# A change to a kernel

A Trainium2 kernel in Tile. Each change is traced through the code before it is run; then its result is given, and at the end why.

## The inputs

From the reference program:

~~~python
D_MODEL = 1024
BATCH = 1
SEQ = 1024
DEPTH = 1
GRID_W = 64
CTX_LEN = 256
N_MIXERS = 3
NORM_EPS = 1e-6
MOD_CHUNKS = 6
SHORT_CONV_WIDTH = 4
SHORT_CONV_PAD = (2, 1)
LRU_WIDTH = 1280
LRU_BLOCKS = 10
LRU_BLOCK = LRU_WIDTH // LRU_BLOCKS
RG_C = 8.0
HGRN_HEAD_DIM = 128
HGRN_HEADS = D_MODEL // HGRN_HEAD_DIM
HGRN_CHUNK = 32
SSD_INNER = 2 * D_MODEL
SSD_HEAD_DIM = 64
SSD_HEADS = SSD_INNER // SSD_HEAD_DIM
SSD_GROUPS = 8
SSD_HPG = SSD_HEADS // SSD_GROUPS
SSD_STATE = 128
SSD_BC = SSD_GROUPS * SSD_STATE
SSD_CONV_DIM = SSD_INNER + 2 * SSD_BC
SSD_CHUNK = 64
FFN_HIDDEN = 2816
FFN_CONV = 3
kernel_name = 'hybrid_rglru_hgrn2_ssd_convffn_dit'
~~~

The reference program's inputs, by name, type and shape:

~~~text
x: float32 [1, 1024, 1024]
c: float32 [1, 1024]
ctx: float32 [1, 256, 1024]
c_ctx: float32 [1024]
mod_w: float32 [1, 1024, 6144]
mod_b: float32 [1, 6144]
ffn_w_up: float32 [1, 1024, 5632]
ffn_conv_w: float32 [1, 3, 3, 5632]
ffn_conv_b: float32 [1, 5632]
ffn_w_down: float32 [1, 2816, 1024]
lru_w_in: float32 [1, 1024, 2560]
lru_conv_w: float32 [1, 4, 1280]
lru_conv_b: float32 [1, 1280]
lru_gate_w: float32 [1, 2, 2, 10, 128, 128]
lru_gate_b: float32 [1, 2, 2, 10, 128]
lru_lambda: float32 [1, 2, 1280]
lru_w_out: float32 [1, 1280, 1024]
hgrn_lb_logits: float32 [1, 2, 1024]
hgrn_w_in: float32 [0, 1024, 5120]
hgrn_norm_w: float32 [0, 128]
hgrn_w_out: float32 [0, 1024, 1024]
ssd_w_in: float32 [0, 1024, 6208]
ssd_conv_w: float32 [0, 4, 4096]
ssd_conv_b: float32 [0, 4096]
ssd_dt_bias: float32 [0, 2, 32]
ssd_a_log: float32 [0, 2, 32]
ssd_d: float32 [0, 32]
ssd_norm_w: float32 [0, 2048]
ssd_w_out: float32 [0, 2048, 1024]
final_norm_w: float32 [1024]
~~~

## The kernel

This version passes the check below.

~~~python
from contextlib import ExitStack
import numpy as np
import concourse.bacc as bacc
import concourse.bass as bass
import concourse.tile as tile
from concourse import mybir
from concourse.masks import make_identity
from concourse._compat import with_exitstack
F32 = mybir.dt.float32
F32R = mybir.dt.float32r
AF = mybir.ActivationFunctionType
ALU = mybir.AluOpType
ENG = mybir.EngineType
PSUM = bass.MemoryType.PSUM
NOSYNC = mybir.DependencyInfo(mybir.DependencyClass.NoSync, mybir.DependencyReason.DATA)
P = 128
D = 1024
KD = D // P
CTX = 256
LAT = 1024
NTOK = CTX + LAT
LRU = 1280
NCH = LRU // P
FH = 2816
NF = FH // P
EPS = 1e-6
GW = 64
ROWS = LAT // GW
CHUNKS = ((0, 512), (512, 512), (1024, 256))
ON_PE = {(0, 0), (1, 0)} | {(k, 1) for k in (0, 1, 2, 4, 6)}
REP = 16
AHEAD_PE = 2
AHEAD_DVE = 2
YLAG = 4
LO_DVE = {6, 7}
XSPLIT = ((0, 512), (512, 1024), (1024, NTOK))
XLO_POOL = {1}
HS_POOL = 8
GROUPS = tuple((j, j + 1) for j in range(0, NF, 2))
DOWN_LAST = {40: 3, 41: 1, 42: 2, 43: 3}
ON_ACT = {(9, 0), (9, 1)}
GL_POOL = set(range(2, 20))
SPLIT = 704
C_CW = 0
C_CB = C_CW + 4 * NCH
C_GB = C_CB + NCH
C_LAM = C_GB + 4 * NCH
C_FW = C_LAM + 2 * NCH
C_FB = C_FW + 9 * 2 * NF
C_MB = C_FB + 2 * NF
C_C = C_MB + 6 * KD
NPAR = C_C + 2 * KD
@with_exitstack
def tile_kernel(ctx: ExitStack, tc: tile.TileContext, x, cx, par, mod_b, mod1, mod2, wyx, gw, w_out, w_up, w_down, fw, out):
    nc = tc.nc
    V, S, G, T = nc.vector, nc.scalar, nc.gpsimd, nc.tensor
    act = S.activation
    load = nc.sync.dma_start
    last = [None]
    def ordered(ins):
        if last[0] is not None:
            tc.add_manual_dep(ins.ins, last[0], NOSYNC, reason="table sets")
        last[0] = ins.ins.name
        return ins
    def pool(name, bufs=1, side=None, **kw):
        return tc.alloc_tile_pool(name=name, bufs=bufs, side=side, reuse_waits="tile", **kw)
    def lo_part(eng, lo, src, hi):
        eng.tensor_tensor(lo, src, hi.bitcast(F32), op=ALU.subtract)
    def mm(o, w, r, start, stop):
        T.matmul(o, w, r, start=start, stop=stop)
    const = ctx.enter_context(tc.tile_pool(name="const", bufs=1))
    ident = const.tile([P, P], F32, name="ident")
    make_identity(nc, ident)
    ones = const.tile([P, P], F32, name="ones")
    V.memset(ones, 1.0)
    pr = const.tile([P, NPAR], F32, name="pr")
    load(pr, par)
    silu_c = const.tile([P, KD, 2], F32, name="silu_c")
    V.tensor_scalar(pr[:, C_MB + KD:C_MB + 2 * KD], pr[:, C_MB + KD:C_MB + 2 * KD], 1.0, None, op0=ALU.add)
    md1 = const.tile([P, KD, 2, 2], F32, name="md1")
    eps = const.tile([P, 1], F32, name="eps")
    V.memset(eps, EPS)
    stat = const.tile([P, 4, 26], F32, name="stat")
    def newton(rs, sd, nv, between=lambda: None):
        V.reciprocal(rs, sd)
        between()
        if rs.shape[1] == 1:
            V.scalar_tensor_tensor(sd, rs, rs, nv, op0=ALU.mult, op1=ALU.mult)
        else:
            V.tensor_tensor(sd, rs, rs, op=ALU.mult)
            V.tensor_tensor(sd, sd, nv, op=ALU.mult)
        V.scalar_tensor_tensor(rs, sd, 1.5, rs, op0=ALU.add, op1=ALU.mult)
    def rstd_of(n, srcs, junks, between=lambda: None):
        m = len(srcs)
        ss, nv, sd, rs = (stat[:, i, n:n + m] for i in range(4))
        for i, (src, junk) in enumerate(zip(srcs, junks)):
            act(junk, src, AF.Square, accum_out=ss[:, i:i + 1])
        ordered(act(sd, ss, AF.Sqrt, bias=eps, scale=1.0 / D))
        V.tensor_scalar(nv, ss, -0.5 / D, -0.5 * EPS, op0=ALU.mult, op1=ALU.add)
        newton(rs, sd, nv, between)
        return [rs[:, i:i + 1] for i in range(m)]
    dr = ctx.enter_context(tc.tile_pool(name="dr", bufs=1, space=bass.MemoryType.DRAM))
    gp = pool("gp", side="right")
    g1 = gp.tile([P, D], F32, name="g1")
    g2 = gp.tile([P, D], F32, name="g2")
    rp = pool("rp", side="right")
    sh2 = rp.tile([P, D], F32, name="sh2")
    sc2 = rp.tile([P, D], F32, name="sc2")
    hp = pool("h", side="right")
    hh = [hp.tile([P, NTOK], F32R, name=f"hh{k}") for k in range(KD)]
    hl = [hp.tile([P, NTOK], F32R, name=f"hl{k}") for k in range(KD)]
    wp = pool("w")
    ps_x = pool("ps_x", side="right", space=PSUM)
    ps_b = pool("ps_b", bufs=5, space=PSUM)
    def bank():
        return ps_b.tile([P, 512], F32, tag="pb", name="pb")
    def split(raw, lo_eng):
        wh = wp.tile([P, KD, P], F32R, tag="wh", name="wh", bufs=3)
        wl = wp.tile([P, KD, P], F32R, tag="wl", name="wl", bufs=3)
        S.copy(wh, raw)
        lo_part(lo_eng, wl, raw, wh)
        return wh, wl
    def load_weight(n):
        raw = wp.tile([P, KD, P], F32, tag="raw", name="raw", bufs=2)
        load(raw, wyx[n].rearrange("p (k m) -> p k m", k=KD))
        return raw
    def weight(n, lo_eng):
        return split(load_weight(n), lo_eng)
    def k_step_late(outs, spans, w, k):
        wh, wl = w
        for i, (ws, hs) in enumerate(((wh, hh), (wl, hh), (wh, hl))):
            for o, (a, n) in zip(outs, spans):
                mm(o, ws[:, k], hs[k][:, a:a + n], k == 0 and i == 0, k == KD - 1 and i == 2)
    def k_step(outs, spans, w, k):
        wh, wl = w
        for o, (a, n) in zip(outs, spans):
            mm(o, wh[:, k], hh[k][:, a:a + n], k == 0, False)
            mm(o, wh[:, k], hl[k][:, a:a + n], False, False)
        for o, (a, n) in zip(outs, spans):
            mm(o, wl[:, k], hh[k][:, a:a + n], False, k == KD - 1)
    YS = ((CTX, 512), (CTX + 512, 512))
    def x_outs():
        xp = ps_x.tile([P, 1536], F32, tag="xp", name="xp")
        return xp, [xp[:, a:a + n] for a, n in CHUNKS]
    p0 = pool("p0")
    xT = p0.tile([P, KD, NTOK], F32, name="xT")
    def head_load(src):
        t = p0.tile([P, D], F32, tag="ld", name="ld", bufs=8)
        load(t, src)
        return t
    def x_load(i):
        return head_load(cx[i * P:(i + 1) * P] if i < 2 else x[(i - 2) * P:(i - 1) * P])
    def mod_load(k):
        return [head_load(mod1[k, :, s * D:(s + 1) * D]) for s in range(2)]
    def mod_b1(k, s):
        return pr[:, C_MB + s * KD + k:C_MB + s * KD + k + 1]
    def mod_pe(k):
        for s in range(2):
            if (k, s) in ON_PE:
                i = 2 * k + s
                pm = pm_all[:, 2 * REP * i:2 * REP * (i + 1)]
                for kk in range(KD):
                    mm(pm.rearrange("p (r v) -> p r v", v=2), mr[k][s][:, kk * P:(kk + 1) * P], silu_c[:, kk].unsqueeze(1).to_broadcast([P, REP, 2]), kk == 0, kk == KD - 1)
                pms[k, s] = pm
    def mod_dve(k):
        for s in range(2):
            if (k, s) not in ON_PE:
                for v, row in enumerate((sh2, sc2)):
                    V.scalar_tensor_tensor(hl[KD - 1][:, :D], mr[k][s], 1.0, row, op0=ALU.mult, op1=ALU.mult, accum_out=md1[:, k, s, v:v + 1])
                V.tensor_scalar(md1[:, k, s], md1[:, k, s], mod_b1(k, s), None, op0=ALU.add)
    def modulate(k):
        for s in range(2):
            if (k, s) in ON_PE:
                act(md1[:, k, s], pms.pop((k, s))[:, :2], AF.Identity, bias=mod_b1(k, s))
        hf = xT[:, k]
        for v, t in ((1, slice(0, CTX)), (0, slice(CTX, NTOK))):
            act(hf[:, t], hf[:, t], AF.Identity, bias=md1[:, k, 0, v:v + 1], scale=md1[:, k, 1, v:v + 1])
        last[0] = S.copy(hh[k], hf).ins.name
        lo_part(V if k in LO_DVE else G, hl[k], hf, hh[k])
    def evac(p):
        for j, pts in zip((2 * p, 2 * p + 1), tps.pop(p)):
            for q, pt in enumerate(pts):
                o, pv = xT[:, 4 * q:4 * q + 4, j * P:(j + 1) * P], pt.rearrange("p (a b) -> p a b", a=4)
                (V.tensor_copy if j % 2 or q else S.copy)(o, pv)
                yield
    mr, pms, tps = {}, {}, {}
    def mod_start(k):
        mod_dve(k)
        mod_pe(k)
    with tc.manual_schedule(engines={ENG.PE, ENG.DVE, ENG.Activation}):
        act(silu_c, pr[:, C_C:].rearrange("p (t k) -> p k t", t=2), AF.Silu)
        act(stat[:, 0, :1], eps, AF.Sqrt)
        xts = [x_load(j) for j in range(4)]
        bp, _ = x_outs()
        bcs = [bp[:, :512], bp[:, 512:1024], bp[:, 1024:], bank()]
        for i, pb in enumerate(bcs):
            v, q = divmod(i, 2)
            for k in range(4):
                dg = xT[:, i, k * P:(k + 1) * P]
                V.tensor_scalar(dg, ident, silu_c[:, 4 * q + k, v:v + 1], None, op0=ALU.mult)
                mm(pb[:, k * P:(k + 1) * P], ones, dg, True, True)
        pm_all = bank()
        for p in range(5):
            js = (2 * p, 2 * p + 1)
            ev = evac(p - 1) if p else iter(())
            rss = rstd_of(2 * p, xts[2 * p:2 * p + 2], [(hh[j] if j < KD else hl[j - KD])[:, :D] for j in js], lambda: next(ev, None))
            tps[p] = []
            for a in range(2):
                if (p, a) == (4, 0):
                    mod_pe(0)
                xt = xts[2 * p + a]
                if a:
                    G.tensor_tensor(xt, xt, rss[a].to_broadcast([P, D]), op=ALU.mult)
                else:
                    V.tensor_scalar(xt, xt, rss[a], None, op0=ALU.mult)
                pts = [bank(), bank()]
                for k in range(KD):
                    T.transpose(pts[k // 4][:, k % 4 * P:(k % 4 + 1) * P], xt[:, k * P:(k + 1) * P], ident)
                tps[p].append(pts)
                next(ev, None)
            for _ in ev:
                pass
            if p == 1:
                for i, pb in enumerate(bcs):
                    (S.copy if i < 2 else V.tensor_copy)((sh2, sc2)[i // 2][:, i % 2 * 512:i % 2 * 512 + 512], pb)
            if p < 3:
                xts += [x_load(2 * p + j) for j in (4, 5)]
            if p == 2:
                w_x = load_weight(NCH)
            if p >= 2:
                mr[p - 2] = mod_load(p - 2)
        w_y = load_weight(0)
        mr.update((k, mod_load(k)) for k in range(3, KD))
        for _ in evac(4):
            pass
        n_pe, n_dve = 1, 0
        w_x = split(w_x, G)
        def mods_to(a, b):
            nonlocal n_pe, n_dve
            while n_dve < min(a, KD):
                mod_dve(n_dve)
                n_dve += 1
            while n_pe < min(b, KD):
                mod_pe(n_pe)
                n_pe += 1
        mods_to(1, 1)
        modulate(0)
        mods_to(1 + AHEAD_DVE, 2)
        xp, xo0 = x_outs()
        y0 = [bank(), bank()]
        for k in range(KD + YLAG):
            if k == 0:
                w_y = split(w_y, G)
            if k + 1 < KD:
                modulate(k + 1)
            mods_to(k + 2 + AHEAD_DVE, k + 2 + AHEAD_PE)
            if k < KD:
                k_step_late(xo0, CHUNKS, w_x, k)
            if k >= YLAG:
                k_step(y0, YS, w_y, k - YLAG)
    NL = 2 * NCH
    lam = pr[:, C_LAM:C_LAM + NL]
    sp = const.tile([P, 6, NL], F32, name="sp")
    ordered(act(sp[:, 0], lam, AF.Abs))
    ordered(act(sp[:, 0], sp[:, 0], AF.Exp, scale=-1.0))
    V.tensor_scalar(sp[:, 1], sp[:, 0], 2.0, None, op0=ALU.add)
    V.reciprocal(sp[:, 1], sp[:, 1])
    V.tensor_tensor(sp[:, 1], sp[:, 1], sp[:, 0], op=ALU.mult)
    V.tensor_tensor(sp[:, 2], sp[:, 1], sp[:, 1], op=ALU.mult)
    V.memset(sp[:, 3], 1.0 / 19.0)
    for n in (17, 15, 13, 11, 9, 7, 5, 3, 1):
        V.tensor_tensor(sp[:, 3], sp[:, 3], sp[:, 2], op=ALU.mult)
        V.tensor_scalar(sp[:, 3], sp[:, 3], 1.0 / n, None, op0=ALU.add)
    V.scalar_tensor_tensor(sp[:, 3], sp[:, 3], 2.0, sp[:, 1], op0=ALU.mult, op1=ALU.mult)
    V.tensor_scalar(sp[:, 0], lam, -1.0, 0.0, op0=ALU.mult, op1=ALU.max)
    V.tensor_tensor(sp[:, 3], sp[:, 3], sp[:, 0], op=ALU.add)
    V.tensor_scalar(sp[:, 4], sp[:, 3], -8.0, None, op0=ALU.mult)
    V.tensor_scalar(sp[:, 5], sp[:, 3], 4.0, None, op0=ALU.mult)
    p0.release()
    gwp = pool("gwp")
    wk = pool("wk")
    mp = pool("mp")
    def mod_part(cols):
        acc = mp.tile([P, 512], F32, tag="macc", name="macc", bufs=2)
        G.memset(acc, 0.0)
        load(acc[0:1], mod_b[:, cols + 2 * D:cols + 2 * D + 512])
        for kk in range(KD):
            r = mp.tile([P, 512], F32, tag="mraw", name="mraw", bufs=3)
            load(r, mod2[kk * P:(kk + 1) * P, cols:cols + 512])
            V.scalar_tensor_tensor(acc, r, silu_c[:, kk, 0:1], acc, op0=ALU.mult, op1=ALU.add)
        return acc
    def mod_row(dst, cols, add):
        acc = mod_part(cols)
        pb = bank()
        mm(pb, ones, acc, True, True)
        V.tensor_scalar(dst[:, cols % D:cols % D + 512], pb, add, None, op0=ALU.add)
    mods = [lambda n=n, c=c: mod_row((g1, sh2, sc2, g2)[n], n * D + c, float(n == 2)) for n in range(4) for c in (0, 512)]
    rgd = dr.tile([NCH - 2, P, LAT], F32, name="rgd")
    rgd2 = [dr.tile([P, LAT], F32, name=f"rgd{t}") for t in (NCH - 2, NCH - 1)]
    def gate_weight(t):
        raw = wp.tile([P, 4, P], F32, tag="raw", name="raw", bufs=2)
        load(raw, gw[t].rearrange("p (k m) -> p k m", k=4))
        wh = gwp.tile([P, 4, P], F32R, tag="gh", name="gwh")
        wl = gwp.tile([P, 4, P], F32R, tag="gl", name="gwl")
        S.copy(wh, raw)
        lo_part(G, wl, raw, wh)
        return wh, wl
    def y_done(yb):
        gy = wk.tile([P, LAT], F32, tag="gy", name="gy", bufs=2)
        for q in range(2):
            ordered(act(gy[:, q * 512:(q + 1) * 512], yb[q], AF.Gelu_apprx_tanh))
        return gy
    def y_mm(w):
        yb = [bank(), bank()]
        for q in range(2):
            for k in range(KD):
                k_step(yb[q:q + 1], YS[q:q + 1], w, k)
        return yb
    def conv(t, xp):
        cw = [pr[:, C_CW + t * 4 + i:C_CW + t * 4 + i + 1] for i in range(4)]
        cb = pr[:, C_CB + t:C_CB + t + 1]
        xc = wk.tile([P, NTOK], F32, tag="xc", name="xc")
        act(xc, xp[:, :NTOK], AF.Identity, bias=cb, scale=cw[2])
        for tap in (0, 1, 3):
            s = tap - 2
            for a, b in ((0, CTX), (CTX, NTOK)):
                oa, ob = max(a, a - s), min(b, b - s)
                V.scalar_tensor_tensor(xc[:, oa:ob], xp[:, oa + s:ob + s], cw[tap], xc[:, oa:ob], op0=ALU.mult, op1=ALU.add)
        xh = wk.tile([P, NTOK], F32R, tag="xh", name="xh")
        xl = wk.tile([P, NTOK], F32R, tag="xl", name="xl")
        for i, (a, b) in enumerate(XSPLIT):
            S.copy(xh[:, a:b], xc[:, a:b])
            lo_part(G if i in XLO_POOL else V, xl[:, a:b], xc[:, a:b], xh[:, a:b])
        return xc, xh, xl
    sigs = []
    def gates(t, xc, xh, xl, wh, wl):
        sigs.clear()
        r_t, i_t = {}, {}
        for d in range(2):
            for g in range(2):
                j = 2 * d + g
                gb = pr[:, C_GB + j * NCH + t:C_GB + j * NCH + t + 1]
                dst = wk.tile([P, NTOK], F32, tag="rb"[g], name="rb"[g], bufs=2)
                (r_t, i_t)[g][d] = dst
                bs = [bank() for _ in CHUNKS]
                for b, (a, n) in zip(bs, CHUNKS):
                    mm(b[:, :n], wh[:, j], xh[:, a:a + n], True, False)
                    mm(b[:, :n], wh[:, j], xl[:, a:a + n], False, False)
                    mm(b[:, :n], wl[:, j], xh[:, a:a + n], False, True)
                for b, (a, n) in zip(bs, CHUNKS):
                    o = dst[:, a:a + n] if g == 0 else b[:, :n]
                    sigs.append(ordered(act(o, b[:, :n], AF.Sigmoid, bias=gb)).ins.name)
                    if g:
                        V.tensor_tensor(dst[:, a:a + n], b[:, :n], xc[:, a:a + n], op=ALU.mult)
        return r_t, i_t
    def recur(t, r_t, i_t, gy):
        a_t = {}
        for d in range(2):
            c = d * NCH + t
            a_t[d] = wk.tile([P, NTOK], F32, tag="a", name="a", bufs=2)
            ordered(act(a_t[d], r_t[d], AF.Exp, scale=sp[:, 4, c:c + 1]))
            ordered(act(r_t[d], r_t[d], AF.Tanh, scale=sp[:, 5, c:c + 1]))
        for d in range(2):
            ordered(act(r_t[d], r_t[d], AF.Sqrt))
            V.scalar_tensor_tensor(r_t[d], a_t[d], 1.0, r_t[d], op0=ALU.add, op1=ALU.mult)
            V.tensor_tensor(i_t[d], i_t[d], r_t[d], op=ALU.mult)
            at, bt = a_t[d], i_t[d]
            if d == 0:
                V.tensor_tensor_scan(at, at, bt, 0.0, op0=ALU.mult, op1=ALU.add)
            else:
                V.tensor_tensor_scan(at[:, CTX - 1::-1], at[:, CTX - 1::-1], bt[:, CTX - 1::-1], 0.0, op0=ALU.mult, op1=ALU.add)
                V.tensor_tensor_scan(at[:, NTOK - 1:CTX - 1:-1], at[:, NTOK - 1:CTX - 1:-1], bt[:, NTOK - 1:CTX - 1:-1], at[:, 0:1], op0=ALU.mult, op1=ALU.add)
        hs = wk.tile([P, LAT], F32, tag="hs", name="hs", bufs=2)
        V.tensor_tensor(hs, a_t[0][:, CTX:], a_t[1][:, CTX:], op=ALU.add)
        (G if t < HS_POOL else V).tensor_tensor(hs, hs, gy, op=ALU.mult)
        load(rgd[t] if t < NCH - 2 else rgd2[t - NCH + 2], hs)
        return hs
    wpairs = {}
    def wo_pair(pl, c, m, after=None, lo=G):
        raw = wp.tile([P, 2, 512], F32, tag="raw", name="wor", bufs=2)
        load(raw, w_out[2 * m * P:(2 * m + 2) * P, c * 512:(c + 1) * 512].rearrange("(k p) n -> p k n", p=P))
        wh = pl.tile([P, 2, 512], F32R, tag="wh", name="woh", bufs=3)
        wl = pl.tile([P, 2, 512], F32R, tag="wl", name="wol", bufs=3)
        ins = S.copy(wh, raw)
        if after:
            tc.add_manual_dep(ins.ins, after, NOSYNC, reason="keep the gates first")
        lo_part(lo, wl, raw, wh)
        wpairs[c, m] = wh, wl
    def rg_part(i, c, hi):
        pl = op0 if c == 0 and i % 4 >= 2 else op
        gh = pl.tile([P, NCH, P], F32R, tag="rgh", name="rgh", bufs=2)
        gl = pl.tile([P, NCH, P], F32R, tag="rgl", name="rgl", bufs=2)
        raw = pl.tile([P, NCH - 2, P], F32, tag="rgr", name="rgr")
        cols = slice(i * P, (i + 1) * P)
        load(raw, rgd[:, :, cols].rearrange("t p n -> p t n"))
        hi(gh[:, :NCH - 2], raw)
        lo_part(V, gl[:, :NCH - 2], raw, gh[:, :NCH - 2])
        m = 1 + c
        r2 = op.tile([P, 2, P], F32, tag="rg2", name="rg2", bufs=2)
        for j in range(m):
            load(r2[:, j], rgd2[j][:, cols])
        S.copy(gh[:, NCH - 2:NCH - 2 + m], r2[:, :m])
        lo_part(V, gl[:, NCH - 2:NCH - 2 + m], r2[:, :m], gh[:, NCH - 2:NCH - 2 + m])
        return gh, gl
    wg = gate_weight(0)
    wx = weight(NCH + 1, G)
    xs = conv(0, xp)
    gy = y_done(y0)
    wy = weight(1, G)
    for t in range(NCH):
        r_t, i_t = gates(t, *xs, *wg)
        if t < NCH - 1:
            wg = gate_weight(t + 1)
            xp, xo = x_outs()
            for k in range(KD):
                k_step(xo, CHUNKS, wx, k)
            if t < NCH - 2:
                wx = weight(NCH + t + 2, G)
            xs = conv(t + 1, xp)
            recur(t, r_t, i_t, gy)
            yb = y_mm(wy)
            if t < NCH - 2:
                wy = weight(t + 2, G)
            gy = y_done(yb)
            if t == NCH - 2:
                for m in range(2):
                    wo_pair(wp, 0, m)
        else:
            mp.release()
            hp.release()
            op = pool("op", side="right")
            op0 = pool("op0", side="right")
            rg_first = [rg_part(0, 0, V.tensor_copy)]
            for m in range(2, 5):
                wo_pair(op, 0, m, sigs[3 * m - 2])
            hs = recur(t, r_t, i_t, gy)
            rg_first += [rg_part(i, 0, V.tensor_copy) for i in range(1, 4)]
        if 0 < t <= len(mods):
            mods[t - 1]()
    ps_x.release()
    r9h = op0.tile([P, LAT], F32R, name="r9h")
    r9l = op0.tile([P, LAT], F32R, name="r9l")
    S.copy(r9h, hs)
    lo_part(V, r9l, hs, r9h)
    wo_pair(wp, 1, 0)
    wk.release()
    gwp.release()
    x1p = pool("x1")
    x1 = [x1p.tile([P, D], F32, name=f"x1_{i}") for i in range(KD)]
    def weight_up(n):
        raw = wp.tile([P, KD, P], F32, tag="raw", name="raw", bufs=2)
        load(raw, w_up[n].rearrange("p (k m) -> p k m", k=KD))
        return split(raw, G)
    tiles = [n for j in range(NF) for n in (j, NF + j)]
    wu = {}
    us = {}
    def up_psum(pos):
        return (ps_u2 if pos % 3 == 2 else ps_u).tile([P, LAT], F32, tag="u", name="u")
    def up_k(pos, u, q, k):
        wh, wl = wu[tiles[pos]]
        o, s = u[:, q * 512:(q + 1) * 512], slice(q * 512, (q + 1) * 512)
        mm(o, wh[:, k], h2h[:, k, s], k == 0, False)
        mm(o, wh[:, k], h2l[:, k, s], False, False)
        mm(o, wl[:, k], h2h[:, k, s], False, k == KD - 1)
    for c in range(2):
        cs = slice(c * 512, (c + 1) * 512)
        if c:
            op0.release()
            ps_b.release()
            ps_d = pool("ps_d", bufs=2, space=PSUM)
            ps_u = pool("ps_u", bufs=2, space=PSUM)
            ps_t = pool("ps_t", bufs=2, side="right", space=PSUM)
            h2p = pool("h2")
            h2h = h2p.tile([P, KD, LAT], F32R, name="h2h")
            h2l = h2p.tile([P, KD, LAT], F32R, name="h2l")
        for i in range(KD):
            if c == 0:
                load(x1[i], x[i * P:(i + 1) * P])
            rgs = rg_first[i] if c == 0 and i < 4 else rg_part(i, c, S.copy)
            pb = ps_d.tile([P, 512], F32, tag="pd", name="pd") if c else bank()
            for k in range(NCH):
                wh, wl = wpairs[c, k // 2]
                if c == 0 and k == NCH - 1:
                    gh, gl = (r[:, i * P:(i + 1) * P] for r in (r9h, r9l))
                else:
                    gh, gl = (r[:, k] for r in rgs)
                mm(pb, gh, wh[:, k % 2], k == 0, False)
                mm(pb, gl, wh[:, k % 2], False, False)
                mm(pb, gh, wl[:, k % 2], False, k == NCH - 1)
            V.tensor_tensor(pb, pb, g1[:, cs], op=ALU.mult)
            V.tensor_tensor(x1[i][:, cs], pb, x1[i][:, cs], op=ALU.add)
            if c == 0:
                continue
            if i == KD - 1:
                wu[tiles[1]] = weight_up(tiles[1])
                for p in range(2):
                    us[p] = up_psum(p)
                    for k in range(KD):
                        up_k(p, us[p], 0, k)
            xn = op.tile([P, D], F32, tag="xn", name="xn", bufs=2)
            rs, = rstd_of(10 + i, [x1[i]], [xn])
            V.scalar_tensor_tensor(xn, x1[i], rs, sc2, op0=ALU.mult, op1=ALU.mult)
            V.tensor_tensor(xn, xn, sh2, op=ALU.add)
            for q in range(2):
                pt = ps_t.tile([P, 512], F32, tag="pt", name="pt")
                for j in range(4):
                    k = 4 * q + j
                    T.transpose(pt[:, j * P:(j + 1) * P], xn[:, k * P:(k + 1) * P], ident)
                pv = pt.rearrange("p (k n) -> p k n", k=4)
                oh, ol = (t[:, 4 * q:4 * q + 4, i * P:(i + 1) * P] for t in (h2h, h2l))
                S.copy(oh, pv)
                lo_part(V, ol, pv, oh)
        if c == 0:
            for m in range(1, 5):
                wo_pair(wp if m == 1 else op, 1, m, None, V)
            wu[tiles[0]] = weight_up(tiles[0])
    for p in range(2):
        for k in range(KD):
            up_k(p, us[p], 1, k)
    op.release()
    rp.release()
    ps_t.release()
    ps_u2 = pool("ps_u2", side="right", space=PSUM)
    fp = pool("fp", side="right")
    TAPS = [(dy, dx) for dy in (-1, 0, 1) for dx in (-1, 0, 1) if (dy, dx) != (0, 0)]
    def conv2d(pos):
        n = tiles[pos]
        u = us.pop(pos)
        acc = fp.tile([P, LAT], F32, tag="acc", name="acc", bufs=3)
        def w(dy, dx):
            c = C_FW + (3 * (dy + 1) + dx + 1) * 2 * NF + n
            return pr[:, c:c + 1]
        act(acc, u, AF.Identity, bias=pr[:, C_FB + n:C_FB + n + 1], scale=w(0, 0))
        uv = u.rearrange("p (a b) -> p a b", b=GW)
        av = acc.rearrange("p (a b) -> p a b", b=GW)
        for dy, dx in TAPS:
            r0, r1 = max(0, -dy), ROWS - max(0, dy)
            c0, c1 = max(0, -dx), GW - max(0, dx)
            o = av[:, r0:r1, c0:c1]
            V.scalar_tensor_tensor(o, uv[:, r0 + dy:r1 + dy, c0 + dx:c1 + dx], w(dy, dx), o, op0=ALU.mult, op1=ALU.add)
        return acc
    gs, ws = {}, {}
    def down_weight(j, c):
        pl, n, tags = (fp, 512, ("dr", "dh", "dl")) if c is not None else (wp, D, ("raw", "wh", "wl"))
        cs = slice(c * 512, (c + 1) * 512) if c is not None else slice(0, D)
        raw, wh, wl = (pl.tile([P, n], dt, tag=tag, name=tag, bufs=nb)
                       for tag, dt, nb in zip(tags, (F32, F32R, F32R), (2, 4, 4) if c is not None else (2, 3, 3)))
        load(raw, w_down[j * P:(j + 1) * P, cs])
        G.tensor_tensor(raw, raw, g2[:, cs], op=ALU.mult)
        S.copy(wh, raw)
        lo_part(G, wl, raw, wh)
        for q in range(2) if c is None else (c,):
            o = q * 512 if c is None else 0
            ws[j, q] = wh[:, o:o + 512], wl[:, o:o + 512]
    def down(group, i, c, idle_act=False):
        pd = ps_d.tile([P, 512], F32, tag="pd", name="pd")
        ts = slice(i * P, (i + 1) * P)
        for m, j in enumerate(group):
            (wh, wl), (gh, gl) = ws[j, c], gs[j]
            mm(pd, gh[:, ts], wh, m == 0, False)
            mm(pd, gl[:, ts], wh, False, False)
            mm(pd, gh[:, ts], wl, False, m == len(group) - 1)
        xs = x1[i][:, c * 512:(c + 1) * 512]
        if idle_act:
            t = fp.tile([P, 512], F32, tag="dr", name="dt", bufs=2)
            S.copy(t, pd)
            G.tensor_tensor(xs, t, xs, op=ALU.add)
        else:
            V.tensor_tensor(xs, pd, xs, op=ALU.add)
    def prepare(g, c):
        return lambda: [down_weight(j, c) for j in GROUPS[g]]
    NG = len(GROUPS)
    todo = [(0, prepare(0, 0)), (0, prepare(0, 1))]
    for g in range(NG - 1):
        for c in range(2):
            todo += [(1, lambda g=g, i=i, c=c: down(GROUPS[g], i, c, (g, c) in ON_ACT)) for i in range(KD)]
            if g + 1 < NG - 1:
                todo.append((0, prepare(g + 1, c)))
    todo.reverse()
    def down_step(n):
        while n and todo:
            is_product, f = todo.pop()
            f()
            n -= is_product
    for pos in range(len(tiles)):
        n_down = 0 if pos < 5 else DOWN_LAST.get(pos, 4)
        if pos == 4:
            down_step(0)
        if pos > 1:
            us[pos] = up_psum(pos)
            for q in range(2):
                for k in range(KD):
                    up_k(pos, us[pos], q, k)
                    if k % 4 == 3 and n_down:
                        down_step(1)
                        n_down -= 1
        wu.pop(tiles[pos])
        if pos + 2 < len(tiles):
            wu[tiles[pos + 2]] = weight_up(tiles[pos + 2])
        else:
            down_weight(GROUPS[-1][pos + 2 - len(tiles)], None)
        acc = conv2d(pos)
        if pos % 2 == 0:
            aa = acc
        else:
            ordered(act(aa, aa, AF.Silu))
            V.tensor_tensor(aa, aa, acc, op=ALU.mult)
            gh = fp.tile([P, LAT], F32R, tag="gh", name="gh", bufs=4)
            gl = fp.tile([P, LAT], F32R, tag="gl", name="gl", bufs=4)
            S.copy(gh, aa)
            lo_part(G if pos // 2 in GL_POOL else V, gl, aa, gh)
            gs[pos // 2] = gh, gl
    down_step(len(todo))
    fwb = g1
    load(fwb, fw.to_broadcast([P, D]))
    for i in range(KD):
        o = fp.tile([P, D], F32, tag="acc", name="o", bufs=3)
        ss, nv, sd, rs = (stat[:, j, 18 + i:19 + i] for j in range(4))
        for c, part in enumerate((ss, sd)):
            cs = slice(c * 512, (c + 1) * 512)
            down(GROUPS[-1], i, c)
            act(o[:, cs], x1[i][:, cs], AF.Square, accum_out=part)
            if (i, c) != (KD - 1, 1):
                G.tensor_tensor(x1[i][:, cs], x1[i][:, cs], fwb[:, cs], op=ALU.mult)
            if c == 0:
                V.tensor_scalar(nv, ss, -0.5 / D, -0.5 * EPS, op0=ALU.mult, op1=ALU.add)
                V.tensor_scalar(ss, ss, 1.0 / D, EPS, op0=ALU.mult, op1=ALU.add)
        ordered(act(rs, sd, AF.Sqrt, bias=ss, scale=1.0 / D))
        V.scalar_tensor_tensor(nv, sd, -0.5 / D, nv, op0=ALU.mult, op1=ALU.add)
        newton(sd, rs, nv)
        rs = sd
        rows = out[i * P:(i + 1) * P]
        if i < KD - 1:
            V.tensor_scalar(o[:, :SPLIT], x1[i][:, :SPLIT], rs, None, op0=ALU.mult)
            S.mul(o[:, SPLIT:], x1[i][:, SPLIT:], rs)
            load(rows, o)
        else:
            S.mul(o[:, :512], x1[i][:, :512], rs)
            S.dma_start(rows[:, :512], o[:, :512])
            V.scalar_tensor_tensor(o[:, 512:], x1[i][:, 512:], rs, fwb[:, 512:], op0=ALU.mult, op1=ALU.mult)
            load(rows[:, 512:], o[:, 512:])
    for pl in (fp, gp, h2p, x1p, wp):
        pl.release()
    for pl in (ps_u2, ps_u, ps_d):
        pl.release()
def kernel(*, x, c, ctx, c_ctx, mod_w, mod_b, ffn_w_up, ffn_conv_w, ffn_conv_b, ffn_w_down, lru_w_in, lru_conv_w,
           lru_conv_b, lru_gate_w, lru_gate_b, lru_lambda, lru_w_out, final_norm_w, **unused):
    def cols(a):
        return np.asarray(a).reshape(-1, P).T
    def tiles(w):
        n = w.shape[1] // P
        return np.ascontiguousarray(w.reshape(KD, P, n, P).transpose(2, 1, 0, 3).reshape(n, P, KD * P))
    from concourse.bass_utils import run_bass_kernel_spmd
    arr = np.asarray
    mod_w = arr(mod_w)[0]
    par = np.concatenate([
        cols(arr(lru_conv_w)[0].reshape(4, NCH, P).transpose(1, 0, 2)),
        cols(lru_conv_b), cols(lru_gate_b), cols(lru_lambda), cols(ffn_conv_w), cols(ffn_conv_b), cols(mod_b),
        cols(c), cols(c_ctx)], axis=1)
    assert par.shape == (P, NPAR)
    mod1 = np.empty((KD, P, 2, D), np.float32)
    for k in range(KD):
        for s in range(2):
            w = mod_w[:, s * D + k * P:s * D + (k + 1) * P]
            mod1[k, :, s] = w.reshape(KD, P, P).transpose(1, 0, 2).reshape(P, D) if (k, s) in ON_PE else w.T
    gate = arr(lru_gate_w)[0].reshape(4, NCH, P, P).transpose(1, 2, 0, 3).reshape(NCH, P, 4 * P)
    ins = {
        "x": arr(x)[0], "cx": arr(ctx)[0], "par": par, "mod_b": arr(mod_b),
        "mod1": mod1.reshape(KD, P, 2 * D), "mod2": mod_w[:, 2 * D:],
        "wyx": tiles(arr(lru_w_in)[0]), "gw": gate, "w_out": arr(lru_w_out)[0], "w_up": tiles(arr(ffn_w_up)[0]),
        "w_down": arr(ffn_w_down)[0], "fw": arr(final_norm_w).reshape(1, D),
    }
    ins = {k: np.ascontiguousarray(v) for k, v in ins.items()}
    nc = bacc.Bacc("TRN2", target_bir_lowering=False, num_devices=1)
    aps = {k: nc.dram_tensor(f"{k}_dram", v.shape, mybir.dt.from_np(v.dtype), kind="ExternalInput").ap() for k, v in ins.items()}
    out = nc.dram_tensor("out_0_dram", (LAT, D), F32, kind="ExternalOutput").ap()
    with tile.TileContext(nc) as tc:
        tile_kernel(tc, *[aps[k] for k in ins], out)
    nc.finalize()
    r = run_bass_kernel_spmd(nc, [{f"{k}_dram": v for k, v in ins.items()}], core_ids=[0])
    return r.results[0]["out_0_dram"].reshape(1, LAT, D)
~~~

## The check

Each version is built for the chip and then run in the instruction-level simulator with its race detector on. The run must end, and the outputs must be finite and agree with the reference within bounds. A version can fail by a data race, a semaphore race, a deadlock, NaN or inf, wrong values, a read of memory that it has not written, or a refusal by the build. The simulator fills memory that was never written with NaN and refuses most reads of bytes that still belong to an earlier tile. Tile gives a tile its slot at its first write; tiles of one tag take their slots in the order in which the code first writes them, while other ready work may be reordered; a deadlock over slots is found when the kernel is built. The race detector takes semaphore waits and drains, with what follows from them, as order. Queue order serves between TensorE's matmuls and transposes, except in the row-tile case below; on another engine it does not order a compute instruction's write after an earlier compute instruction's read, whatever the distance. It also counts as data races, when nothing orders them, two engines on one PSUM bank and 32-partition quadrant, reads included; two matmuls from different row tiles of one tiling mode into one bank and quadrant; and two Pool instructions in which different Q7 cores both read or both write the same 16 partitions, the cores being counted from each operand's start partition. A wait on an engine's compute instruction covers its earlier compute instructions. Most reads of SBUF or PSUM bytes last written under another tensor's name are refused, padding included.

## Change 1, to the kernel above

~~~diff
--- before.py
+++ after.py
@@ -258,24 +258,6 @@
                 k_step_late(xo0, CHUNKS, w_x, k)
             if k >= YLAG:
                 k_step(y0, YS, w_y, k - YLAG)
-    NL = 2 * NCH
-    lam = pr[:, C_LAM:C_LAM + NL]
-    sp = const.tile([P, 6, NL], F32, name="sp")
-    ordered(act(sp[:, 0], lam, AF.Abs))
-    ordered(act(sp[:, 0], sp[:, 0], AF.Exp, scale=-1.0))
-    V.tensor_scalar(sp[:, 1], sp[:, 0], 2.0, None, op0=ALU.add)
-    V.reciprocal(sp[:, 1], sp[:, 1])
-    V.tensor_tensor(sp[:, 1], sp[:, 1], sp[:, 0], op=ALU.mult)
-    V.tensor_tensor(sp[:, 2], sp[:, 1], sp[:, 1], op=ALU.mult)
-    V.memset(sp[:, 3], 1.0 / 19.0)
-    for n in (17, 15, 13, 11, 9, 7, 5, 3, 1):
-        V.tensor_tensor(sp[:, 3], sp[:, 3], sp[:, 2], op=ALU.mult)
-        V.tensor_scalar(sp[:, 3], sp[:, 3], 1.0 / n, None, op0=ALU.add)
-    V.scalar_tensor_tensor(sp[:, 3], sp[:, 3], 2.0, sp[:, 1], op0=ALU.mult, op1=ALU.mult)
-    V.tensor_scalar(sp[:, 0], lam, -1.0, 0.0, op0=ALU.mult, op1=ALU.max)
-    V.tensor_tensor(sp[:, 3], sp[:, 3], sp[:, 0], op=ALU.add)
-    V.tensor_scalar(sp[:, 4], sp[:, 3], -8.0, None, op0=ALU.mult)
-    V.tensor_scalar(sp[:, 5], sp[:, 3], 4.0, None, op0=ALU.mult)
     p0.release()
     gwp = pool("gwp")
     wk = pool("wk")
@@ -289,12 +271,14 @@
             load(r, mod2[kk * P:(kk + 1) * P, cols:cols + 512])
             V.scalar_tensor_tensor(acc, r, silu_c[:, kk, 0:1], acc, op0=ALU.mult, op1=ALU.add)
         return acc
-    def mod_row(dst, cols, add):
-        acc = mod_part(cols)
+    def mod_sum(acc):
         pb = bank()
         mm(pb, ones, acc, True, True)
-        V.tensor_scalar(dst[:, cols % D:cols % D + 512], pb, add, None, op0=ALU.add)
-    mods = [lambda n=n, c=c: mod_row((g1, sh2, sc2, g2)[n], n * D + c, float(n == 2)) for n in range(4) for c in (0, 512)]
+        return pb
+    def mod_done(n, c, pb):
+        dst = (g1, sh2, sc2, g2)[n]
+        V.tensor_scalar(dst[:, c:c + 512], pb, float(n == 2), None, op0=ALU.add)
+    mods = [(n, c) for n in range(4) for c in (0, 512)]
     rgd = dr.tile([NCH - 2, P, LAT], F32, name="rgd")
     rgd2 = [dr.tile([P, LAT], F32, name=f"rgd{t}") for t in (NCH - 2, NCH - 1)]
     def gate_weight(t):
@@ -310,22 +294,20 @@
         for q in range(2):
             ordered(act(gy[:, q * 512:(q + 1) * 512], yb[q], AF.Gelu_apprx_tanh))
         return gy
-    def y_mm(w):
-        yb = [bank(), bank()]
-        for q in range(2):
-            for k in range(KD):
-                k_step(yb[q:q + 1], YS[q:q + 1], w, k)
-        return yb
-    def conv(t, xp):
-        cw = [pr[:, C_CW + t * 4 + i:C_CW + t * 4 + i + 1] for i in range(4)]
-        cb = pr[:, C_CB + t:C_CB + t + 1]
+    def y_half(yb, q, w):
+        for k in range(KD):
+            k_step(yb[q:q + 1], YS[q:q + 1], w, k)
+    def conv_centre(t, xp):
         xc = wk.tile([P, NTOK], F32, tag="xc", name="xc")
-        act(xc, xp[:, :NTOK], AF.Identity, bias=cb, scale=cw[2])
+        act(xc, xp[:, :NTOK], AF.Identity, bias=pr[:, C_CB + t:C_CB + t + 1], scale=pr[:, C_CW + t * 4 + 2:C_CW + t * 4 + 3])
+        return xc
+    def conv_taps(t, xp, xc):
         for tap in (0, 1, 3):
             s = tap - 2
             for a, b in ((0, CTX), (CTX, NTOK)):
                 oa, ob = max(a, a - s), min(b, b - s)
-                V.scalar_tensor_tensor(xc[:, oa:ob], xp[:, oa + s:ob + s], cw[tap], xc[:, oa:ob], op0=ALU.mult, op1=ALU.add)
+                V.scalar_tensor_tensor(xc[:, oa:ob], xp[:, oa + s:ob + s], pr[:, C_CW + t * 4 + tap:C_CW + t * 4 + tap + 1], xc[:, oa:ob], op0=ALU.mult, op1=ALU.add)
+    def conv_split(xc):
         xh = wk.tile([P, NTOK], F32R, tag="xh", name="xh")
         xl = wk.tile([P, NTOK], F32R, tag="xl", name="xl")
         for i, (a, b) in enumerate(XSPLIT):
@@ -333,48 +315,48 @@
             lo_part(G if i in XLO_POOL else V, xl[:, a:b], xc[:, a:b], xh[:, a:b])
         return xc, xh, xl
     sigs = []
-    def gates(t, xc, xh, xl, wh, wl):
-        sigs.clear()
-        r_t, i_t = {}, {}
-        for d in range(2):
-            for g in range(2):
-                j = 2 * d + g
-                gb = pr[:, C_GB + j * NCH + t:C_GB + j * NCH + t + 1]
-                dst = wk.tile([P, NTOK], F32, tag="rb"[g], name="rb"[g], bufs=2)
-                (r_t, i_t)[g][d] = dst
-                bs = [bank() for _ in CHUNKS]
-                for b, (a, n) in zip(bs, CHUNKS):
-                    mm(b[:, :n], wh[:, j], xh[:, a:a + n], True, False)
-                    mm(b[:, :n], wh[:, j], xl[:, a:a + n], False, False)
-                    mm(b[:, :n], wl[:, j], xh[:, a:a + n], False, True)
-                for b, (a, n) in zip(bs, CHUNKS):
-                    o = dst[:, a:a + n] if g == 0 else b[:, :n]
-                    sigs.append(ordered(act(o, b[:, :n], AF.Sigmoid, bias=gb)).ins.name)
-                    if g:
-                        V.tensor_tensor(dst[:, a:a + n], b[:, :n], xc[:, a:a + n], op=ALU.mult)
-        return r_t, i_t
-    def recur(t, r_t, i_t, gy):
-        a_t = {}
-        for d in range(2):
-            c = d * NCH + t
-            a_t[d] = wk.tile([P, NTOK], F32, tag="a", name="a", bufs=2)
-            ordered(act(a_t[d], r_t[d], AF.Exp, scale=sp[:, 4, c:c + 1]))
-            ordered(act(r_t[d], r_t[d], AF.Tanh, scale=sp[:, 5, c:c + 1]))
-        for d in range(2):
-            ordered(act(r_t[d], r_t[d], AF.Sqrt))
-            V.scalar_tensor_tensor(r_t[d], a_t[d], 1.0, r_t[d], op0=ALU.add, op1=ALU.mult)
-            V.tensor_tensor(i_t[d], i_t[d], r_t[d], op=ALU.mult)
-            at, bt = a_t[d], i_t[d]
-            if d == 0:
-                V.tensor_tensor_scan(at, at, bt, 0.0, op0=ALU.mult, op1=ALU.add)
-            else:
-                V.tensor_tensor_scan(at[:, CTX - 1::-1], at[:, CTX - 1::-1], bt[:, CTX - 1::-1], 0.0, op0=ALU.mult, op1=ALU.add)
-                V.tensor_tensor_scan(at[:, NTOK - 1:CTX - 1:-1], at[:, NTOK - 1:CTX - 1:-1], bt[:, NTOK - 1:CTX - 1:-1], at[:, 0:1], op0=ALU.mult, op1=ALU.add)
+    def gate_mm(xs, w, d, g):
+        _, xh, xl = xs
+        wh, wl = w
+        j = 2 * d + g
+        bs = [bank() for _ in CHUNKS]
+        for b, (a, n) in zip(bs, CHUNKS):
+            mm(b[:, :n], wh[:, j], xh[:, a:a + n], True, False)
+            mm(b[:, :n], wh[:, j], xl[:, a:a + n], False, False)
+            mm(b[:, :n], wl[:, j], xh[:, a:a + n], False, True)
+        return bs
+    def gate_sig(t, d, g, bs):
+        j = 2 * d + g
+        gb = pr[:, C_GB + j * NCH + t:C_GB + j * NCH + t + 1]
+        dst = wk.tile([P, NTOK], F32, tag="rb"[g], name="rb"[g], bufs=2)
+        for b, (a, n) in zip(bs, CHUNKS):
+            o = dst[:, a:a + n] if g == 0 else b[:, :n]
+            sigs.append(ordered(act(o, b[:, :n], AF.Sigmoid, bias=gb)).ins.name)
+        return dst
+    def gate_mul(dst, bs, xc):
+        for b, (a, n) in zip(bs, CHUNKS):
+            V.tensor_tensor(dst[:, a:a + n], b[:, :n], xc[:, a:a + n], op=ALU.mult)
+    def decay(t, d, r):
+        c = d * NCH + t
+        a = wk.tile([P, NTOK], F32, tag="a", name="a", bufs=2)
+        ordered(act(a, r, AF.Exp, scale=sp[:, 4, c:c + 1]))
+        ordered(act(r, r, AF.Tanh, scale=sp[:, 5, c:c + 1]))
+        return a
+    def recur(d, a, r, b):
+        V.scalar_tensor_tensor(r, a, 1.0, r, op0=ALU.add, op1=ALU.mult)
+        V.tensor_tensor(b, b, r, op=ALU.mult)
+        if d == 0:
+            V.tensor_tensor_scan(a, a, b, 0.0, op0=ALU.mult, op1=ALU.add)
+        else:
+            V.tensor_tensor_scan(a[:, CTX - 1::-1], a[:, CTX - 1::-1], b[:, CTX - 1::-1], 0.0, op0=ALU.mult, op1=ALU.add)
+            V.tensor_tensor_scan(a[:, NTOK - 1:CTX - 1:-1], a[:, NTOK - 1:CTX - 1:-1], b[:, NTOK - 1:CTX - 1:-1], a[:, 0:1], op0=ALU.mult, op1=ALU.add)
+    def both(t, a_t):
         hs = wk.tile([P, LAT], F32, tag="hs", name="hs", bufs=2)
         V.tensor_tensor(hs, a_t[0][:, CTX:], a_t[1][:, CTX:], op=ALU.add)
+        return hs
+    def gated(t, hs, gy):
         (G if t < HS_POOL else V).tensor_tensor(hs, hs, gy, op=ALU.mult)
         load(rgd[t] if t < NCH - 2 else rgd2[t - NCH + 2], hs)
-        return hs
     wpairs = {}
     def wo_pair(pl, c, m, after=None, lo=G):
         raw = wp.tile([P, 2, 512], F32, tag="raw", name="wor", bufs=2)
@@ -402,41 +384,118 @@
         S.copy(gh[:, NCH - 2:NCH - 2 + m], r2[:, :m])
         lo_part(V, gl[:, NCH - 2:NCH - 2 + m], r2[:, :m], gh[:, NCH - 2:NCH - 2 + m])
         return gh, gl
-    wg = gate_weight(0)
-    wx = weight(NCH + 1, G)
-    xs = conv(0, xp)
-    gy = y_done(y0)
-    wy = weight(1, G)
-    for t in range(NCH):
-        r_t, i_t = gates(t, *xs, *wg)
-        if t < NCH - 1:
-            wg = gate_weight(t + 1)
+    NL = 2 * NCH
+    lam = pr[:, C_LAM:C_LAM + NL]
+    sp = const.tile([P, 6, NL], F32, name="sp")
+    def softplus_lambda():
+        ordered(act(sp[:, 0], lam, AF.Abs))
+        ordered(act(sp[:, 0], sp[:, 0], AF.Exp, scale=-1.0))
+        V.tensor_scalar(sp[:, 1], sp[:, 0], 2.0, None, op0=ALU.add)
+        V.reciprocal(sp[:, 1], sp[:, 1])
+        V.tensor_tensor(sp[:, 1], sp[:, 1], sp[:, 0], op=ALU.mult)
+        V.tensor_tensor(sp[:, 2], sp[:, 1], sp[:, 1], op=ALU.mult)
+        V.memset(sp[:, 3], 1.0 / 19.0)
+        for n in (17, 15, 13, 11, 9, 7, 5, 3, 1):
+            V.tensor_tensor(sp[:, 3], sp[:, 3], sp[:, 2], op=ALU.mult)
+            V.tensor_scalar(sp[:, 3], sp[:, 3], 1.0 / n, None, op0=ALU.add)
+        V.scalar_tensor_tensor(sp[:, 3], sp[:, 3], 2.0, sp[:, 1], op0=ALU.mult, op1=ALU.mult)
+        V.tensor_scalar(sp[:, 0], lam, -1.0, 0.0, op0=ALU.mult, op1=ALU.max)
+        V.tensor_tensor(sp[:, 3], sp[:, 3], sp[:, 0], op=ALU.add)
+        V.tensor_scalar(sp[:, 4], sp[:, 3], -8.0, None, op0=ALU.mult)
+        V.tensor_scalar(sp[:, 5], sp[:, 3], 4.0, None, op0=ALU.mult)
+    with tc.manual_schedule(engines={ENG.PE, ENG.DVE, ENG.Activation, ENG.Pool}):
+        xc = conv_centre(0, xp)
+        wg = gate_weight(0)
+        wx = weight(NCH + 1, G)
+        conv_taps(0, xp, xc)
+        xs = conv_split(xc)
+        gy = y_done(y0)
+        softplus_lambda()
+        prev = None
+        macc = None
+        def gate(d, g):
+            bs = gate_mm(xs, wg, d, g)
+            (r_t, b_t)[g][d] = dst = gate_sig(t, d, g, bs)
+            return dst, bs
+        for t in range(NCH - 1):
+            r_t, b_t = {}, {}
             xp, xo = x_outs()
-            for k in range(KD):
-                k_step(xo, CHUNKS, wx, k)
+            ks = iter(range(KD))
+            def x_steps(n):
+                for _ in range(n):
+                    k_step(xo, CHUNKS, wx, next(ks))
+            gate(0, 0)
+            x_steps(1)
+            if prev:
+                recur(0, prev[1][0], prev[2][0], prev[3][0])
+            i0 = gate(0, 1)
+            gate_mul(*i0, xs[0])
+            if prev:
+                recur(1, prev[1][1], prev[2][1], prev[3][1])
+                hs = both(prev[0], prev[1])
+            wy = weight(t + 1, G)
+            x_steps(2)
+            wg_next = gate_weight(t + 1)
+            gate(1, 0)
             if t < NCH - 2:
-                wx = weight(NCH + t + 2, G)
-            xs = conv(t + 1, xp)
-            recur(t, r_t, i_t, gy)
-            yb = y_mm(wy)
+                wx_next = weight(NCH + t + 2, G)
+            x_steps(1)
+            i1 = gate(1, 1)
+            gate_mul(*i1, xs[0])
+            if prev:
+                gated(prev[0], hs, prev[4])
+            if 0 < t <= len(mods):
+                macc = mod_part(mods[t - 1][0] * D + mods[t - 1][1])
+            x_steps(4)
+            a_t = {0: decay(t, 0, r_t[0])}
+            xc = conv_centre(t + 1, xp)
+            a_t[1] = decay(t, 1, r_t[1])
+            for d in range(2):
+                ordered(act(r_t[d], r_t[d], AF.Sqrt))
+            conv_taps(t + 1, xp, xc)
+            yb = [bank(), bank()]
+            y_half(yb, 0, wy)
+            pm = mod_sum(macc) if macc is not None else None
+            y_half(yb, 1, wy)
+            xs = conv_split(xc)
+            gy_next = y_done(yb)
+            if pm is not None:
+                mod_done(*mods[t - 1], pm)
+                macc = None
+            wg = wg_next
             if t < NCH - 2:
-                wy = weight(t + 2, G)
-            gy = y_done(yb)
-            if t == NCH - 2:
-                for m in range(2):
-                    wo_pair(wp, 0, m)
-        else:
-            mp.release()
-            hp.release()
-            op = pool("op", side="right")
-            op0 = pool("op0", side="right")
-            rg_first = [rg_part(0, 0, V.tensor_copy)]
-            for m in range(2, 5):
-                wo_pair(op, 0, m, sigs[3 * m - 2])
-            hs = recur(t, r_t, i_t, gy)
-            rg_first += [rg_part(i, 0, V.tensor_copy) for i in range(1, 4)]
-        if 0 < t <= len(mods):
-            mods[t - 1]()
+                wx = wx_next
+            prev = t, a_t, r_t, b_t, gy
+            gy = gy_next
+        t = NCH - 1
+        r_t, b_t = {}, {}
+        gate(0, 0)
+        recur(0, prev[1][0], prev[2][0], prev[3][0])
+        i0 = gate(0, 1)
+        gate_mul(*i0, xs[0])
+        recur(1, prev[1][1], prev[2][1], prev[3][1])
+        hs = both(prev[0], prev[1])
+        gate(1, 0)
+        i1 = gate(1, 1)
+        gated(prev[0], hs, prev[4])
+        gate_mul(*i1, xs[0])
+    for m in range(2):
+        wo_pair(wp, 0, m)
+    mp.release()
+    hp.release()
+    op = pool("op", side="right")
+    op0 = pool("op0", side="right")
+    rg_first = [rg_part(0, 0, V.tensor_copy)]
+    for m in range(2, 5):
+        wo_pair(op, 0, m, sigs[-1])
+    a_t = [decay(t, d, r_t[d]) for d in range(2)]
+    for d in range(2):
+        ordered(act(r_t[d], r_t[d], AF.Sqrt))
+    for d in range(2):
+        recur(d, a_t[d], r_t[d], b_t[d])
+    hs = both(t, a_t)
+    gated(t, hs, gy)
+    rg_first += [rg_part(i, 0, V.tensor_copy) for i in range(1, 4)]
     ps_x.release()
     r9h = op0.tile([P, LAT], F32R, name="r9h")
     r9l = op0.tile([P, LAT], F32R, name="r9l")
~~~

### Trace

1. The diff, hunk by hunk.
 - The `sp` block leaves its place before `p0.release()`. It returns later as `softplus_lambda()`, with the tile still from `const`.
 - `mod_row` becomes `mod_part`, `mod_sum` (one `pb` bank) and `mod_done`. `mods` becomes a list of pairs.
 - `y_mm` becomes `y_half`. `conv` becomes `conv_centre`, `conv_taps` and `conv_split` (tags `xc`, `xh`, `xl`).
 - `gates` becomes `gate_mm` (3 banks), `gate_sig` (tags `r`/`b`) and `gate_mul`. `recur` becomes `decay`, `recur`, `both` and `gated` (tags `a`, `hs`).
 - The main loop is software pipelined, with the recurrence one trip late. It sits in `tc.manual_schedule(engines={PE, DVE, Activation, Pool})`.
 - The last trip is peeled. `wo_pair`, the pool releases and `rg_part` follow it.

2. `sp`. `softplus_lambda()` writes columns 0 to 5 before the loop. The first reader is `decay(0, 0, ...)` with `sp[:, 4, c:c + 1]`. Both carry the same name, and each write precedes its read in the code, so Tile makes the dependency. The `lam` bytes come from `load(pr, par)`. The move is sound.

3. What does the manual region fix? Each named engine keeps the code's order on its own queue. It cannot be one order across engines. In the passing head at p = 1, `bcs[3]` and four transposed banks fill the five of `ps_b`, and `between()` evacuates one before the transposes. The second of the two new banks needs an evacuation written later in the code, and that kernel builds. So a slot may wait on a later-written reader on another engine. It fails only if the waits close a ring.

4. Tag `r`, bufs=2, trip t ≥ 1. `gate(0, 0)` has ACT write `r_{t,0}`, while `r_{t-1,0}` is still read by `recur(0, prev...)`, written later on DVE. Does that ring? DVE's work before that `recur` is `conv_split` and `mod_done` of trip t-1, whose ACT and PE sources come before this sigmoid. `recur(0)` needs `a` and the Sqrt result, also from trip t-1. ACT just stalls until `V.tensor_tensor(b, b, r, ...)` ends. There is no ring here.

5. Tag `b`, bufs=2. The first write of `b_{t,0}` is in `gate_mul`, after `recur(0)` on DVE. `b_{t,1}` comes after `recur(1)`. Tag `a`: `decay(t, 0)` follows `both(prev)`. Tag `gy`: at `y_done(yb)` the live tiles are gy_t and gy_{t+1}, since gy_{t-1} was consumed by `gated` earlier. Two slots suffice in each case.

6. Tag `wh`/`wl` in `wp`, bufs=3. In trip 0 the order is w_x, w_y, wx(11), then wy(1) and wx(12). wy(1) takes w_x's slot, whose matmuls ended in the head, and wx(12) takes w_y's. In trip 4, wy takes the slot of the wx used up in trip 3. Three are live: wx, wy and wx_next. This closes.

7. Tags `gh`/`gl`. The unchanged lines are `gwp = pool("gwp")`, with `def pool(name, bufs=1, ...)`, and `wh = gwp.tile([P, 4, P], F32R, tag="gh", name="gwh")` with no `bufs=`. There is one slot. The old loop called `gate_weight(t + 1)` after `gates(t, ...)` had written all four gates. The new loop has:
 - `wg_next = gate_weight(t + 1)`
 - `gate(1, 0)`
 - `x_steps(1)`
 - `i1 = gate(1, 1)`

 Both later gates read the current `wg`, namely `wh[:, 2]` and `wh[:, 3]`. So `S.copy(wh, raw)` inside `gate_weight(t + 1)` may first write the slot only after the matmuls of `gate(1, 1)` have read the old tile.

8. Is that wait harmless, as in step 4? The ACT queue in trip 0 runs: Sigmoid(0,0) x3, Sigmoid(0,1) x3, copy for wy(1), the copy of `gwh` for trip 1, Sigmoid(1,0) x3, copy for wx(12), Sigmoid(1,1) x3. ACT is in the manual set, so Sigmoid(1,0) cannot go ahead of the `gwh` copy.

9. PE side, trip 0. `ps_b` has `bufs=5`, each one bank, and `gate_mm` takes `bs = [bank() for _ in CHUNKS]`, 3 banks. Gate (0,0)'s banks come free at its sigmoids, and gate (0,1)'s at `gate_mul(*i0, xs[0])` on DVE. Neither depends on the copy. Gate (1,0) writes 3 banks, which are read only by Sigmoid(1,0), behind the copy. The most that can be free for gate (1,1) is 5 - 3 = 2. Its third chunk, 256 columns at 1024, needs a third bank.

10. The ring:
 - the ACT `gwh` copy waits for the last matmuls of gate (1,1), third chunk, which read `wh[:, 3]` of the old tile;
 - those matmuls wait for a `pb` slot, which only Sigmoid(1,0) can free;
 - Sigmoid(1,0) waits behind the `gwh` copy on ACT.

 Could another `pb` tile supply the bank? y0's two banks are freed by `y_done(y0)` before the loop and already count among the five. No mod or y bank is open at that point. `xp` lives in `ps_x` and gives nothing to `ps_b`. Each trip repeats this, and trip 0 already closes the ring. Even if one program order across engines held, the copy would still stand before the readers it waits for.

11. The Pool side has a similar wait. `lo_part(G, wl, raw, wh)` for `gl` reads the new `wh`, so it stands behind the same copy. It only adds another victim of the ring.

12. Remaining places, briefly.
 - Trip 8's `mods[t - 1]` is mods[7], the last, and `macc` stays None in trip 0, so the indices hold.
 - `mod_sum` takes one bank while yb holds two, so 3 of 5.
 - `xp` is first written after the previous `conv_taps`, in DVE order before it, so its single slot is free.
 - The gate products run on DVE, so Pool never reads PSUM. `gated` on Pool reads only SBUF.
 - After the region, `recur` for the last trip has `a_t` as a list indexed 0 and 1, which works for `both`.
 - `mp.release()` and `hp.release()` come after the last users.

13. Weighing. No race or wrong value was found, and the tile sizes are unchanged. The one fault is the prefetch of the gate weight into a one-slot tag ahead of two gates that still read it, with five banks too few to let both gates' matmuls finish. It is certain under the fixed engine order and arises in the first trip. The forecast is a slot deadlock, to be found when the kernel is built.

Verdict before the run: it deadlocks (chance of passing: 4 in 100).

### Result

The version deadlocked.

~~~text
DeadlockException: Deadlock detected!
Tile mraw_1103 (needed by I-1104, InstDMACopy from kernel.py::271) is waiting for a slot of tag 'mraw' (without tag= or offset=, a tile's tag is its name) of pool 'mp' (bufs=3); all of that tag's slots are held by mraw_1094, mraw_1097, mraw_1100.
Tile gwh_788 (needed by I-790, InstTensorCopy from kernel.py::289) is waiting for a slot of tag 'gh' of pool 'gwp' (bufs=1); all of that tag's slots are held by gwh_660.
Tile raw_1009 (needed by I-1010, InstDMACopy from kernel.py::125) is waiting for a slot of tag 'raw' (without tag= or offset=, a tile's tag is its name) of pool 'w' (bufs=2); all of that tag's slots are held by raw_786, raw_808.
Tile pb_825 (needed by I-832, InstMatmult from kernel.py::70) is waiting for a slot of tag 'pb' (without tag= or offset=, a tile's tag is its name) of pool 'ps_b' (bufs=5); all of that tag's slots are held by pb_792, pb_793, pb_794, pb_823, pb_824.
If the tiles on a line above must be live at the same time, raise bufs= for their tag or give some of them another tag.
  line 736, in kernel: with tile.TileContext(nc) as tc:
~~~

## Trying a fix

Steps 7 to 10 found this fault: gwh_788 waits for the one 'gh' slot, held by gwh_660; pb_825 lacks a third bank, since pb_792 to pb_794 are gate (1,0)'s and pb_823 and pb_824 gate (1,1)'s. The raw and mraw lines follow from it. The prefetch must come after gate (1,1).

~~~diff
--- before.py
+++ after.py
@@ -436,5 +436,4 @@
             wy = weight(t + 1, G)
             x_steps(2)
-            wg_next = gate_weight(t + 1)
             gate(1, 0)
             if t < NCH - 2:
@@ -442,4 +441,5 @@
             x_steps(1)
             i1 = gate(1, 1)
+            wg_next = gate_weight(t + 1)
             gate_mul(*i1, xs[0])
             if prev:
~~~

The gwh copy now stands behind all twelve sigmoids of its trip on ACT, so gate (1,0)'s banks come free and gate (1,1) can finish reading the old weight. No slot is added, so space is unchanged. The raw order becomes wy, wx, gate; each is freed by its own copy and Pool subtraction, without a ring. Later trips and the peeled last trip recount clean. A race or a later slot fault hidden by this stop remains the risk, a small one. Chance of passing: 87 in 100.

The patched version passed the check.

The run confirms that the prefetch before the two gates made the ring, and that no slot fault or race behind it shows; the patched version was not run on a chip. The patch cures the fault: the copy now follows the last matmuls that read the old weight. With one slot that copy could not run before the matmuls of `gate(1, 1)` in any case, so the patch gives up only an order that could not run; the rest of the pipeline stays. The try's sentence that the prefetch "must come after gate (1,1)" is too strict: by the bank count of step 9, a place between the two gates would also open this ring, because Sigmoid(1,0) would then stand ahead of the copy. So would a second slot for each of the tags `gh` and `gl`, if space allows; neither was run.

## Why change 1 failed

A tile gets its slot at its first write, and only after the last use of the tile that holds it; the check states the first half. That an engine named in `manual_schedule` keeps the code's order is inferred from the code, and the message and the passing run fit it. So a copy into a one-slot tag must not stand on its queue ahead of work that the old tile's readers need. The kernel before the change called `gate_weight(t + 1)` after `gates(t, ...)` had written all four gates.

On a chip. The build stops while the instructions are being ordered, so no program exists and nothing reaches a chip.

The trace in hindsight. The forecast was right, and steps 7 to 10 decided it. Step 12 gives a false reason for `xp`: "in DVE order before it". The first writer of `xp` is a PE matmul, so the single slot's wait places it after `conv_taps`, not DVE order; its conclusion holds. The pass of the patched version settles that the slot reuse of steps 4 to 6 builds, since the patch leaves those tags' sizes alone. That the ring closed in the first trip is likely from the message's numbers, not printed in it.

To carry over. When a write that must reuse a held slot is moved under a manual schedule, check that every reader of the old tile can finish without anything queued behind that write on its own engine, counting the slots, PSUM banks included, that those readers still need.
